# A change to a kernel

A Trainium2 kernel in Tile. Each change is traced through the code before it is run; then its result is given, and at the end why.

## The inputs

From the reference program:

~~~python
D_MODEL = 2048
BATCH = 1
SEQ = 256
DEPTH = 2
HEAD_DIM = 128
MIX_WIDTH = D_MODEL
A_HEADS = 4
A_NOPE = 128
A_ROPE = 64
A_V = 128
Q_LORA_RANK = 448
KV_LORA_RANK = 512
B_HEADS = 6
B_KV_HEADS = 2
B_GROUP = B_HEADS // B_KV_HEADS
GRID_W = 64
C_HEADS = 6
C_BRANCHES = ((128, 1), (512, 4), (2048, 16))
D_FF = 4 * D_MODEL
ROPE_THETA = 10000.0
Q_BLOCK = 128
EPS = 1e-6
NEG_INF = -1e30
IN_SIZES = (Q_LORA_RANK, KV_LORA_RANK, A_ROPE,
            B_HEADS * HEAD_DIM, B_KV_HEADS * HEAD_DIM, B_KV_HEADS * HEAD_DIM,
            C_HEADS * HEAD_DIM, C_HEADS * HEAD_DIM, C_HEADS * HEAD_DIM)
IN_WIDTH = sum(IN_SIZES)
OUT_SIZES = (A_HEADS * A_V, B_HEADS * HEAD_DIM, C_HEADS * HEAD_DIM)
kernel_name = "hymba_style_mla_gqa2d_dilated_encoder"
_drawn_inputs = setup_inputs
def setup_inputs(seed: int = 0) -> dict:
    key = jax.random.key(seed)
    ks = jax.random.split(key, 16)
    f32 = jnp.float32
    def nrm(k, shape, scale):
        return jax.random.normal(k, shape, f32) * scale
    def gain(k, shape):
        return 1.0 + 0.02 * jax.random.normal(k, shape, f32)
    return {
        "x": jax.random.normal(ks[0], (BATCH, SEQ, D_MODEL), f32),
        "ln1_g": gain(ks[1], (DEPTH, D_MODEL)),
        "w_in": nrm(ks[2], (DEPTH, D_MODEL, IN_WIDTH), D_MODEL ** -0.5),
        "g_q_a": gain(ks[3], (DEPTH, Q_LORA_RANK)),
        "w_uq": nrm(ks[4], (DEPTH, Q_LORA_RANK, A_HEADS * (A_NOPE + A_ROPE)), Q_LORA_RANK ** -0.5),
        "g_kv_a": gain(ks[5], (DEPTH, KV_LORA_RANK)),
        "w_ukv": nrm(ks[6], (DEPTH, KV_LORA_RANK, A_HEADS * (A_NOPE + A_V)), KV_LORA_RANK ** -0.5),
        "g_qn_b": gain(ks[7], (DEPTH, HEAD_DIM)),
        "g_kn_b": gain(ks[8], (DEPTH, HEAD_DIM)),
        "g_out": gain(ks[9], (DEPTH, MIX_WIDTH)),
        "w_out": nrm(ks[10], (DEPTH, MIX_WIDTH, D_MODEL), MIX_WIDTH ** -0.5),
        "ln2_g": gain(ks[11], (DEPTH, D_MODEL)),
        "w_ff1": nrm(ks[12], (DEPTH, D_MODEL, D_FF), D_MODEL ** -0.5),
        "w_ff2": nrm(ks[13], (DEPTH, D_FF, D_MODEL), D_FF ** -0.5),
        "ln_f_g": gain(ks[14], (D_MODEL,)),
    }
def setup_inputs(seed=0):
    import zlib
    import numpy as np
    out = dict(_drawn_inputs(seed))
    spreads = {}
    factors = {'g_q_a': 8.0,
     'g_kv_a': 4.593,
     'g_qn_b': 6.376,
     'g_kn_b': 6.73,
     'g_out': 2.99,
     'ln2_g': 3.117,
     'ln_f_g': 2.822}
    for name, (base, spread) in spreads.items():
        noise = np.random.default_rng([zlib.crc32(name.encode()), seed]).standard_normal(out[name].shape)
        drawn = base * np.exp(spread * noise) if base else spread * noise
        out[name] = __import__('jax').numpy.asarray(drawn.astype(out[name].dtype))
    for name, factor in factors.items():
        out[name] = (out[name] * factor).astype(out[name].dtype)
    return out
~~~

## The kernel

This version passes the check below.

~~~python
import math
from collections import defaultdict
from contextlib import ExitStack
import concourse.bass as bass
import concourse.tile as tile
from concourse import mybir
from concourse.masks import make_identity
from concourse._compat import with_exitstack
F32 = mybir.dt.float32
F32R = mybir.dt.float32r
AF = mybir.ActivationFunctionType
ALU = mybir.AluOpType
AX = mybir.AxisListType
PSUM = bass.MemoryType.PSUM
P = 128
T = 256
D = 2048
KT = 16
DEPTH = 2
EPS = 1e-6
NG = 58
HL_BUFS = 5
RAW_BUFS = 5
WARM = 12
def split_chunks(n):
    return [n] if n <= 1024 else [n // 2, n // 2]
GROUP = {"s": 0, "a": 0, "b": 0, "u": 1, "v": 0, "c": 0, "o": 2, "p": 2, "w": 2, "f": 3, "g": 4}
NGROUP = 5
def layer_units():
    names = [f"s{c}" for c in range(4)] + [f"a{m}" for m in range(4, 8)]
    names += ["b0", "b1", "un", "b2", "b3", "ur", "b4", "b5", "uk", "b6", "b7", "uv"]
    names += [f"v{k}" for k in range(8)]
    names += [f"c{m}" for m in range(12)]
    names += [f"o{m}" for m in range(8)]
    names += [f"p{m}" for m in range(8, 16)]
    names += [f"w{j}" for j in range(4)]
    for q in range(4):
        names += [f"f{16 * q + m}" for m in range(16)]
        names += [f"g{16 * q + m}" for m in range(16)]
    cols = {"ur": 1024, "o": 1280, "w": 1536}
    return [(n, cols.get(n, cols.get(n[0], 2048))) for n in names]
UNITS = layer_units()
POS = {n: i for i, (n, _) in enumerate(UNITS)}
X2_ORDER = list(range(8, 16)) + list(range(8))
@with_exitstack
def kernel_body(
    ctx: ExitStack,
    tc: tile.TileContext,
    xin: bass.AP,
    ws: list,
    gains: bass.AP,
    tabs: bass.AP,
    out: bass.AP,
):
    nc = tc.nc
    pe, act, dve, pool, sp = nc.tensor, nc.scalar, nc.vector, nc.gpsimd, nc.sync
    ctx.enter_context(tc.manual_schedule())
    const = ctx.enter_context(tc.tile_pool(name="const", bufs=1))
    sb = ctx.enter_context(tc.tile_pool(name="sb", bufs=1))
    ps = ctx.enter_context(tc.tile_pool(name="ps", bufs=1, space=PSUM))
    uid = [0]
    def nm(s):
        uid[0] += 1
        return f"{s}_{uid[0]}"
    def ring(dt=F32):
        return sb.tile([P, 512], dt, tag="ring", name=nm("ring"), bufs=29)
    def hxt():
        return sb.tile([P, 512], F32R, tag="hx", name=nm("hx"), bufs=16)
    def t1k():
        return sb.tile([P, T], F32, tag="t", name=nm("t"), bufs=6)
    def z2():
        return sb.tile([P, 512], F32, tag="z2", name=nm("z2"), bufs=3)
    def stat(n):
        return sb.tile([P, n], F32, tag=f"st{n}", name=nm("st"), bufs=8)
    def accbank():
        return ps.tile([P, 512], F32, tag="acc", name=nm("acc"), bufs=4)
    def attbank():
        return ps.tile([P, 512], F32, tag="att", name=nm("att"), bufs=3)
    units = [(l,) + u for l in range(DEPTH) for u in UNITS]
    chunks = []
    unit_chunks = []
    off = defaultdict(int)
    for (l, name, n) in units:
        ids = []
        g = l * NGROUP + GROUP[name[0]]
        for c in split_chunks(n):
            ids.append(len(chunks))
            chunks.append((g, off[g], c))
            off[g] += P * c
        unit_chunks.append(ids)
    raw_t, hi_t, lo_t = {}, {}, {}
    loaded = [0]
    splitted = [0]
    def load_to(c):
        while loaded[0] < min(c, len(chunks)):
            k = loaded[0]
            g, o, n = chunks[k]
            t = sb.tile([P, 1024], F32, tag="raw", name=nm("raw"), bufs=RAW_BUFS)
            sp.dma_start(out=t[:, :n], in_=ws[g][o:o + P * n].rearrange("(p n) -> p n", n=n))
            raw_t[k] = t
            loaded[0] += 1
    def split_to(c):
        while splitted[0] < min(c, len(chunks)):
            k = splitted[0]
            load_to(k + 1)
            n = chunks[k][2]
            t = raw_t.pop(k)
            hi = sb.tile([P, 1024], F32R, tag="hi", name=nm("hi"), bufs=HL_BUFS)
            lo = sb.tile([P, 1024], F32R, tag="lo", name=nm("lo"), bufs=HL_BUFS)
            act.activation(out=hi[:, :n], in_=t[:, :n], func=AF.Copy)
            dve.tensor_tensor(out=lo[:, :n], in0=t[:, :n], in1=hi[:, :n].bitcast(F32), op=ALU.subtract)
            hi_t[k], lo_t[k] = hi, lo
            splitted[0] += 1
            load_to(splitted[0] + RAW_BUFS)
    ones = const.tile([P, P], F32, name="ones")
    pool.memset(ones, 1.0)
    small = ps.tile([P, 512], F32, name="small")
    for _ in range(WARM):
        pe.matmul(small[:, :P], ones, ones, start=True, stop=True)
    g_sb = const.tile([P, 2 * NG + 16], F32, name="g_sb")
    act.dma_start(out=g_sb, in_=gains)
    xt = [const.tile([P, 2 * T], F32, name=f"xt{g}") for g in range(8)]
    for g in range(8):
        sp.dma_start(out=xt[g], in_=xin[g])
        load_to(min(g + 1, RAW_BUFS))
    ident = const.tile([P, P], F32, name="ident")
    make_identity(nc, ident)
    nhalf = const.tile([P, 16], F32, name="nhalf")
    pool.memset(nhalf, -0.5)
    def xs(m):
        return xt[m // 2][:, (m % 2) * T:(m % 2 + 1) * T]
    def gcol(l, base, k):
        c = l * NG + base + k
        return g_sb[:, c:c + 1]
    G_LN1, G_LN2, G_OUT, G_QA, G_KVA, G_QN, G_KN = 0, 16, 32, 48, 52, 56, 57
    def scaled_split(dst, src, g):
        act.activation(out=dst[:, :T], in_=src, func=AF.Copy, scale=g)
        dve.scalar_tensor_tensor(out=dst[:, T:], in0=src, scalar=g, in1=dst[:, :T].bitcast(F32),
                                 op0=ALU.mult, op1=ALU.subtract)
    def new_acc():
        return sb.tile([P, T], F32, tag="sacc", name=nm("sacc"), bufs=3)
    def add_sq(acc, src, first, n=P):
        if first:
            pool.tensor_tensor(out=acc[:n], in0=src, in1=src, op=ALU.mult)
            return
        s = sb.tile([P, 512], F32, tag="sq", name=nm("sq"), bufs=2)
        pool.tensor_tensor(out=s[:n, :T], in0=src, in1=src, op=ALU.mult)
        pool.tensor_tensor(out=acc[:n], in0=acc[:n], in1=s[:n, :T], op=ALU.add)
    nsum = [0]
    def sums_tile():
        nsum[0] += 1
        c = 16 * (nsum[0] % 8)
        return small[:, c:c + 16]
    def token_sums(b, col, src):
        for tb in range(2):
            pe.matmul(b[:, col + tb:col + tb + 1], src[:, tb * P:(tb + 1) * P], ones[:, 0:1],
                      start=True, stop=True)
    def rsqrt_mean(sums, n, w):
        ms = stat(w)
        r = stat(w)
        dve.tensor_scalar(out=ms, in0=sums, scalar1=1.0 / n, scalar2=EPS, op0=ALU.mult, op1=ALU.add)
        pool.tensor_tensor(out=r, in0=ms, in1=nhalf[:, :w], op=ALU.pow)
        return r
    def bcast_diag(r):
        d = t1k()
        for i in range(2):
            dve.tensor_scalar(out=d[:, i * P:(i + 1) * P], in0=ident, scalar1=r[:, i:i + 1], scalar2=None,
                              op0=ALU.mult)
        return d
    def bcast_mm(d):
        b = small[:, T:]
        for i in range(2):
            pe.matmul(b[:, i * P:(i + 1) * P], ones, d[:, i * P:(i + 1) * P], start=True, stop=True)
        return b
    def bcast_copy(b):
        t = rb_tile()
        act.activation(out=t, in_=b, func=AF.Copy)
        return t
    def rb_tile():
        return sb.tile([P, T], F32, tag="rb", name=nm("rb"), bufs=3)
    def zevac(acc, dst):
        t = t1k()
        act.activation(out=t, in_=acc[:, T:], func=AF.Copy)
        dve.tensor_tensor(out=dst, in0=acc[:, :T], in1=t, op=ALU.add)
    def resid3(acc, m):
        t = t1k()
        act.activation(out=t, in_=acc[:, T:], func=AF.Copy)
        dve.tensor_tensor(out=xs(m), in0=acc[:, :T], in1=xs(m), op=ALU.add)
        pool.tensor_tensor(out=xs(m), in0=xs(m), in1=t, op=ALU.add)
    def resid(acc, m):
        dve.tensor_tensor(out=xs(m), in0=acc[:, :T], in1=xs(m), op=ALU.add)
        dve.tensor_tensor(out=xs(m), in0=acc[:, T:], in1=xs(m), op=ALU.add)
    sched = defaultdict(list)
    nslots = len(units)
    per_layer = nslots // DEPTH
    slot_pe = {}
    slot_ev = {}
    def wtile(i, t, w=P):
        ids = unit_chunks[i]
        per = chunks[ids[0]][2] // w
        c = ids[t // per]
        o = (t % per) * w
        return hi_t[c][:, o:o + w], lo_t[c][:, o:o + w]
    def mm_tile(i, t0, srcs, acc):
        n = len(srcs)
        for k in range(n):
            h, lo = wtile(i, t0 + k)
            s = srcs[k]
            pe.matmul(acc, h, s, start=k == 0, stop=False)
            pe.matmul(acc[:, T:], lo, s[:, :T], start=False, stop=k == n - 1)
    def layer(l):
        base = l * per_layer
        st = layer_state[l]
        def at(name, pos, f, d=0):
            i = POS[name] if isinstance(name, str) else name
            sched[base + i + d, pos].append(f)
        def define(name, f, e):
            slot_pe[base + POS[name]], slot_ev[base + POS[name]] = f, e
        hx = st["hx"]
        def load_tables():
            st["ta"] = ring()
            act.dma_start(out=st["ta"], in_=tabs[0])
            st["tb"] = ring()
            act.dma_start(out=st["tb"], in_=tabs[1])
        def gain_tables():
            for k, gi in (("tbq", G_QN), ("tbk", G_KN)):
                t = ring()
                dve.tensor_scalar(out=t, in0=st["tb"], scalar1=gcol(l, gi, 0), scalar2=None, op0=ALU.mult)
                st[k] = t
        def rope32(z, tab):
            zc = z.rearrange("p (a t) -> p a t", t=T)
            t1 = z2()
            t2 = z2()
            c = tab[:, 0:T].unsqueeze(1).to_broadcast([P, 2, T])
            s_ = tab[:, T:2 * T].unsqueeze(1).to_broadcast([P, 2, T])
            v1 = t1.rearrange("p (a t) -> p a t", t=T)
            v2 = t2.rearrange("p (a t) -> p a t", t=T)
            for eng, d, s in ((dve, 96, 64), (pool, 0, 32), (pool, 32, 0), (pool, 64, 96)):
                eng.tensor_tensor(out=v2[d:d + 32], in0=zc[s:s + 32], in1=s_[s:s + 32], op=ALU.mult)
            pool.tensor_tensor(out=v1, in0=zc, in1=c, op=ALU.mult)
            return t1, t2
        def rope_add(t1, t2):
            d = ring()
            dve.tensor_tensor(out=d, in0=t1, in1=t2, op=ALU.add)
            return d
        def gemm_acc(name, t0, srcs, acc=None):
            if acc is None:
                acc = accbank()
            mm_tile(base + POS[name], t0, srcs, acc)
            return acc
        at("s1", "post", load_tables)
        at("s3", "post", gain_tables)
        def a_ev(m, acc):
            if m == 0:
                st["cq"], st["ckv"] = [], []
                st["accq"], st["acckv"] = new_acc(), new_acc()
            z = t1k()
            zevac(acc, z)
            d = ring(F32R)
            if m < 4:
                scaled_split(d, z, gcol(l, G_QA, m))
                st["cq"].append(d)
                if m < 3:
                    add_sq(st["accq"], z, m == 0)
                else:
                    add_sq(st["accq"], z[0:64], False, 64)
                    st["kr"] = sb.tile([P, T], F32, tag="kr", name=nm("kr"), bufs=1)
                    dve.tensor_copy(out=st["kr"][64:128], in_=z[64:128])
            else:
                scaled_split(d, z, gcol(l, G_KVA, m - 4))
                st["ckv"].append(d)
                add_sq(st["acckv"], z, m == 4)
        def mk_s(c):
            def f():
                if c == 0:
                    st["accs"] = [accbank() for _ in range(4)]
                for k in range(4):
                    s = hx[4 * c + k]
                    for m in range(4):
                        h, lo = wtile(base + POS[f"s{c}"], 4 * k + m)
                        a = st["accs"][m]
                        pe.matmul(a, h, s, start=c + k == 0, stop=False)
                        pe.matmul(a[:, T:], lo, s[:, :T], start=False, stop=c + k == 6)
            def e():
                if c == 3:
                    for m in range(4):
                        a_ev(m, st["accs"][m])
            define(f"s{c}", f, e)
        def mk_a(m):
            def f():
                st["acc"] = gemm_acc(f"a{m}", 0, hx, attbank() if m < 6 else None)
            define(f"a{m}", f, lambda: a_ev(m, st["acc"]))
        for m in range(4):
            mk_s(m)
            mk_a(4 + m)
        def sums(key, *srcs):
            def f():
                b = st["sum_" + key] = sums_tile()
                for i, s in enumerate(srcs):
                    token_sums(b, 2 * i, s())
            return f
        def diag(key):
            def f():
                st["diag"] = bcast_diag(st[key])
            return f
        def bmm():
            st["bc"] = bcast_mm(st["diag"])
        def bcp(key):
            def f():
                st[key] = bcast_copy(st["bc"])
            return f
        def r1_fin():
            r1 = st["r1"] = rsqrt_mean(st["sum_x"][:, 0:2], D, 2)
            st["r1sq"], st["r1h"] = stat(2), stat(2)
            dve.tensor_tensor(out=st["r1sq"], in0=r1, in1=r1, op=ALU.mult)
            dve.tensor_scalar(out=st["r1h"], in0=r1, scalar1=1.0 / math.sqrt(128), scalar2=None, op0=ALU.mult)
        at("a6", "ext", sums("x", lambda: st["accx"]))
        at("a7", "pre", r1_fin)
        at("a7", "post", diag("r1"))
        at("a7", "ext", bmm)
        at("b0", "pre", bcp("r1b"))
        def kpe():
            z, ta = st["kr"], st["ta"]
            k = ring()
            t1, t2 = t1k(), t1k()
            pool.tensor_tensor(out=t1[64:128], in0=z[64:128], in1=ta[64:128, 0:T], op=ALU.mult)
            dve.tensor_tensor(out=t2[64:96], in0=z[96:128], in1=ta[96:128, T:], op=ALU.mult)
            dve.tensor_tensor(out=t2[96:128], in0=z[64:96], in1=ta[64:96, T:], op=ALU.mult)
            dve.tensor_tensor(out=t1[64:128], in0=t1[64:128], in1=t2[64:128], op=ALU.add)
            dve.tensor_tensor(out=k[64:128, :T], in0=t1[64:128], in1=st["r1b"][64:128], op=ALU.mult)
            act.activation(out=k[0:64, :T], in_=k[64:128, :T], func=AF.Copy)
            st["kpe"] = k
        at("b0", "post", kpe)
        def rq_fin():
            b = st["sum_q"]
            t, r = stat(4), stat(4)
            dve.scalar_tensor_tensor(out=t[:, 0:2], in0=b[:, 0:2], scalar=1.0 / 448, in1=st["r1sq"],
                                     op0=ALU.mult, op1=ALU.mult)
            dve.scalar_tensor_tensor(out=t[:, 2:4], in0=b[:, 2:4], scalar=1.0 / 512, in1=st["r1sq"],
                                     op0=ALU.mult, op1=ALU.mult)
            dve.tensor_scalar(out=t, in0=t, scalar1=EPS, scalar2=None, op0=ALU.add)
            pool.tensor_tensor(out=r, in0=t, in1=nhalf[:, :4], op=ALU.pow)
            st["rq_r"] = r
        def rq_fin2():
            r = st["rq_r"]
            st["rqh"], st["rkv"] = stat(2), stat(2)
            dve.scalar_tensor_tensor(out=st["rqh"], in0=r[:, 0:2], scalar=1.0 / math.sqrt(192), in1=st["r1"],
                                     op0=ALU.mult, op1=ALU.mult)
            dve.tensor_tensor(out=st["rkv"], in0=r[:, 2:4], in1=st["r1"], op=ALU.mult)
        at("b0", "ext", sums("q", lambda: st["accq"], lambda: st["acckv"]))
        at("b1", "pre", rq_fin)
        at("b1", "post", rq_fin2)
        at("b1", "post", diag("rkv"))
        at("b1", "ext", bmm)
        at("un", "pre", bcp("rkvb"))
        def mk_b(m):
            def f():
                st["acc"] = gemm_acc(f"b{m}", 0, hx)
            def e():
                if m == 0:
                    st["bq"] = []
                    st["ssb"] = stat(16)
                if m % 2 == 0:
                    st["zb"] = z2()
                zevac(st["acc"], st["zb"][:, (m % 2) * T:(m % 2 + 1) * T])
            define(f"b{m}", f, e)
        for m in range(8):
            mk_b(m)
        def b_sq():
            s = st["sqb"] = sb.tile([P, 512], F32, tag="sq", name=nm("sq"), bufs=2)
            pool.tensor_tensor(out=s, in0=st["zb"], in1=st["zb"], op=ALU.mult)
        def b_rope(p):
            st["br", p] = rope32(st["zb"], st["tbq"] if p < 3 else st["tbk"])
        def b_rope2(p):
            st["bq"].append(rope_add(*st["br", p]))
        def b_sum_copy(p):
            dve.tensor_copy(out=st["ssb"][:, 4 * p:4 * p + 4], in_=st["sum_b"][:, 0:4])
        for p, name in enumerate(("un", "ur", "uk", "uv")):
            at(name, "pre", b_sq)
            at(name, "mid", lambda p=p: b_rope(p))
            at(name, "mid", lambda p=p: b_rope2(p), 1)
            at(name, "ext", sums("b", lambda: st["sqb"], lambda: st["sqb"][:, T:]))
            at(name, "pre", lambda p=p: b_sum_copy(p), 1)
        def rb_fin():
            ssv = st["ssb"].rearrange("p (h t) -> p h t", t=2)
            t, r = stat(16), stat(16)
            tv = t.rearrange("p (h t) -> p h t", t=2)
            r1sq = st["r1sq"].unsqueeze(1).to_broadcast([P, 8, 2])
            dve.scalar_tensor_tensor(out=tv, in0=ssv, scalar=1.0 / 128, in1=r1sq, op0=ALU.mult, op1=ALU.mult)
            dve.tensor_scalar(out=t, in0=t, scalar1=EPS, scalar2=None, op0=ALU.add)
            pool.tensor_tensor(out=r, in0=t, in1=nhalf[:, :16], op=ALU.pow)
            st["rb_r"] = r
        def rb_fin2():
            rv = st["rb_r"].rearrange("p (h t) -> p h t", t=2)
            r1 = st["r1"].unsqueeze(1)
            rs = st["rbh"] = stat(16)
            rsv = rs.rearrange("p (h t) -> p h t", t=2)
            dve.scalar_tensor_tensor(out=rsv[:, 0:6], in0=rv[:, 0:6], scalar=1.0 / math.sqrt(128),
                                     in1=r1.to_broadcast([P, 6, 2]), op0=ALU.mult, op1=ALU.mult)
            dve.tensor_tensor(out=rsv[:, 6:8], in0=rv[:, 6:8], in1=r1.to_broadcast([P, 2, 2]), op=ALU.mult)
            st["rk0"], st["rk1"] = rs[:, 12:14], rs[:, 14:16]
        def kb_scale(j):
            def f():
                b = bcast_copy(st["bc"])
                k = st["bq"][3][:, j * T:(j + 1) * T]
                pool.tensor_tensor(out=k, in0=k, in1=b, op=ALU.mult)
            return f
        at("v0", "pre", rb_fin)
        at("v0", "post", rb_fin2)
        for j in range(2):
            at(f"v{j}", "post", diag(f"rk{j}"))
            at(f"v{j}", "ext", bmm)
            at(f"v{j + 1}", "pre", kb_scale(j))
        def un_pe():
            st["accs"] = [gemm_acc("un", 4 * h, st["cq"]) for h in range(4)]
        def un_ev(j):
            d = ring()
            for k in range(2):
                zevac(st["accs"][2 * j + k], d[:, k * T:(k + 1) * T])
            st.setdefault("qn", []).append(d)
        def ur_pe():
            st["accs"] = [gemm_acc("ur", 4 * j, st["cq"]) for j in range(2)]
        def ur_ev():
            st["zr"] = z2()
            for k in range(2):
                zevac(st["accs"][k], st["zr"][:, k * T:(k + 1) * T])
        def ur_rope():
            st["qrr"] = rope32(st["zr"], st["ta"])
        def ur_rope2():
            st["qr"] = rope_add(*st["qrr"])
        def uk_pe():
            st["accs"] = [gemm_acc("uk", 4 * h, st["ckv"]) for h in range(4)]
        def uk_ev(j):
            d = ring()
            for k in range(2):
                s = d[:, k * T:(k + 1) * T]
                zevac(st["accs"][2 * j + k], s)
                pool.tensor_tensor(out=s, in0=s, in1=st["rkvb"], op=ALU.mult)
            st.setdefault("kn", []).append(d)
        def v_mm(name, srcs, k0, kt):
            for k in range(4):
                h, lo = wtile(base + POS[name], k, 512)
                s = srcs[k0 + k]
                first, last = k0 + k == 0, k0 + k == kt - 1
                for tb in range(2):
                    a = st["accv"][tb]
                    sh = s[:, tb * P:(tb + 1) * P]
                    sl = s[:, T + tb * P:T + (tb + 1) * P]
                    pe.matmul(a, sh, h, start=first, stop=False)
                    pe.matmul(a, sh, lo, start=False, stop=False)
                    pe.matmul(a, sl, h, start=False, stop=last)
        def v_ev(scale):
            vs = [ring(), ring()]
            for tb in range(2):
                act.activation(out=vs[tb], in_=st["accv"][tb], func=AF.Copy, scale=scale[:, tb:tb + 1])
            return vs
        def uv_pe():
            st["accv"] = [accbank(), accbank()]
            v_mm("uv", st["ckv"], 0, 4)
        def uv_ev():
            st["va"] = v_ev(st["rkv"])
        define("un", un_pe, lambda: un_ev(1))
        at("un", "post", lambda: un_ev(0))
        define("ur", ur_pe, ur_ev)
        define("uk", uk_pe, lambda: uk_ev(1))
        at("uk", "post", lambda: uk_ev(0))
        define("uv", uv_pe, uv_ev)
        at("b4", "mid", ur_rope)
        at("b5", "mid", ur_rope2)
        def mk_v(k):
            def f():
                if k % 4 == 0:
                    st["accv"] = [accbank(), accbank()]
                v_mm(f"v{k}", hx, (k % 4) * 4, 16)
            def e():
                if k % 4 == 3:
                    st.setdefault("v", []).append(v_ev(st["r1"]))
            define(f"v{k}", f, e)
        for k in range(8):
            mk_v(k)
        def c_tables():
            src = ring()
            act.dma_start(out=src, in_=tabs[2])
            st["tc"] = src
            st["mask"] = ring()
            act.dma_start(out=st["mask"], in_=tabs[3])
        def c_tables2():
            st["cc"], st["sc"] = ring(), ring()
            for t, o in ((st["cc"], 0), (st["sc"], T)):
                src = st["tc"][:, o:o + T]
                dve.tensor_copy(out=t[:, :T], in_=src)
                dve.tensor_tensor(out=t[:, T:], in0=src, in1=st["r1b"], op=ALU.mult)
        at("uv", "post", c_tables)
        at("v2", "post", c_tables2)
        def mk_c(m):
            def f():
                st["acc"] = gemm_acc(f"c{m}", 0, hx)
            def e():
                if m == 0:
                    st["cqk"] = []
                if m % 2 == 0:
                    st["zc"] = z2()
                zevac(st["acc"], st["zc"][:, (m % 2) * T:(m % 2 + 1) * T])
            define(f"c{m}", f, e)
        def c_rope():
            z = st["zc"]
            t1, t2 = z2(), z2()
            pool.tensor_tensor(out=t1, in0=z, in1=st["cc"], op=ALU.mult)
            for eng, d, s in ((dve, 0, 64), (pool, 64, 0)):
                eng.tensor_tensor(out=t2[d:d + 64], in0=z[s:s + 64], in1=st["sc"][s:s + 64], op=ALU.mult)
            st["crr"] = t1, t2
        def c_rope2():
            st["cqk"].append(rope_add(*st["crr"]))
        for m in range(12):
            mk_c(m)
        for h in range(6):
            at(POS["c0"] + 2 * h + 2, "pre", c_rope)
            at(POS["c0"] + 2 * h + 2, "post", c_rope2)
        def s_mm(g, h, hs):
            b = hs["s"] = attbank()
            for tb in range(2):
                o = b[:, tb * T:(tb + 1) * T]
                ts_ = slice(tb * P, (tb + 1) * P)
                if g == "A":
                    c0 = (h % 2) * T
                    q = st["qn"][h // 2][:, c0:c0 + T]
                    k = st["kn"][h // 2][:, c0:c0 + T]
                    r0 = (h % 2) * 64
                    qr = st["qr"][r0:r0 + 64, (h // 2) * T:(h // 2 + 1) * T]
                    kr = st["kpe"][r0:r0 + 64, :T]
                    pe.matmul(o, q[:, ts_], k, start=True, stop=False)
                    pe.matmul(o, qr[:, ts_], kr, start=False, stop=True)
                elif g == "B":
                    q = st["bq"][h // 2][:, (h % 2) * T:(h % 2 + 1) * T]
                    k = st["bq"][3][:, (h // 3) * T:(h // 3 + 1) * T]
                    pe.matmul(o, q[:, ts_], k, start=True, stop=True)
                else:
                    qk = st["cqk"][h]
                    pe.matmul(o, qk[:, ts_], qk[:, T:], start=True, stop=True)
        def s_max(g, h, hs):
            p = hs["p"] = sb.tile([P, 512], F32, tag="pp", name=nm("p"), bufs=3)
            b = hs["s"]
            mx, nb = stat(2), stat(2)
            pv, bv = p.rearrange("p (a t) -> p a t", t=T), b.rearrange("p (a t) -> p a t", t=T)
            if g == "C":
                for tb in range(2):
                    dve.scalar_tensor_tensor(out=pv[:, tb], in0=bv[:, tb], scalar=st["r1h"][:, tb:tb + 1],
                                             in1=st["mask"][:, tb * T:(tb + 1) * T], op0=ALU.mult, op1=ALU.add)
                dve.tensor_reduce(out=mx, in_=pv, axis=AX.X, op=ALU.max)
                dve.tensor_scalar(out=nb, in0=mx, scalar1=-1.0, scalar2=None, op0=ALU.mult)
                hs["sc"], hs["src"] = None, p
            else:
                sc = st["rqh"] if g == "A" else st["rbh"][:, 2 * h:2 * h + 2]
                dve.tensor_reduce(out=mx, in_=bv, axis=AX.X, op=ALU.max)
                dve.scalar_tensor_tensor(out=nb, in0=mx, scalar=-1.0, in1=sc, op0=ALU.mult, op1=ALU.mult)
                hs["sc"], hs["src"] = sc, b
            hs["nb"] = nb
        def s_exp(hs):
            den = hs["den"] = stat(2)
            sc = hs["sc"]
            for tb in range(2):
                act.activation(out=hs["p"][:, tb * T:(tb + 1) * T], in_=hs["src"][:, tb * T:(tb + 1) * T],
                               func=AF.Exp, bias=hs["nb"][:, tb:tb + 1],
                               scale=1.0 if sc is None else sc[:, tb:tb + 1], accum_out=den[:, tb:tb + 1])
        def s_norm(hs):
            rec = stat(2)
            dve.reciprocal(out=rec, in_=hs["den"])
            for tb in range(2):
                o = hs["p"][:, tb * T:(tb + 1) * T]
                dve.tensor_scalar(out=o, in0=o, scalar1=rec[:, tb:tb + 1], scalar2=None, op0=ALU.mult)
        def transp(hs):
            b = hs["tb"] = attbank()
            p = hs["p"]
            for kb in range(2):
                for tb in range(2):
                    pe.transpose(b[:, kb * T + tb * P:kb * T + (tb + 1) * P],
                                 p[:, tb * T + kb * P:tb * T + (kb + 1) * P], ident)
        def t_copy(hs):
            t = hs["pt"] = sb.tile([P, 512], F32, tag="pp", name=nm("pt"), bufs=3)
            act.activation(out=t, in_=hs["tb"], func=AF.Copy)
        def pv_mm(g, h, hs):
            b = hs["pv"] = attbank()
            for kb in range(2):
                if g == "A":
                    v = st["va"][kb][:, h * P:(h + 1) * P]
                elif g == "B":
                    v = st["v"][0][kb][:, (h // 3) * P:(h // 3 + 1) * P]
                else:
                    c = 2 + h
                    v = st["v"][c // 4][kb][:, (c % 4) * P:(c % 4 + 1) * P]
                pe.matmul(b[:, :T], v, hs["pt"][:, kb * T:(kb + 1) * T], start=kb == 0, stop=kb == 1)
        def o_ev(g, h, hs):
            o = sb.tile([P, T], F32, tag="o", name=nm("o"), bufs=8)
            act.activation(out=o, in_=hs["pv"][:, :T], func=AF.Copy)
            if h == 0:
                st["o" + g] = []
                st["acc" + g] = new_acc()
            add_sq(st["acc" + g], o, h == 0)
            st["o" + g].append(o)
        heads = [("A", h, POS["b7"] + h) for h in range(4)]
        heads += [("B", h, POS["v2"] + h) for h in range(6)]
        heads += [("C", h, POS["c2"] + 2 * h) for h in range(6)]
        for (g, h, s) in heads:
            hs = {}
            at(s + 2, "ext", lambda g=g, h=h, hs=hs: pv_mm(g, h, hs))
            at(s + 1, "ext", lambda hs=hs: transp(hs))
            at(s, "ext", lambda g=g, h=h, hs=hs: s_mm(g, h, hs))
            at(s + 3, "pre", lambda g=g, h=h, hs=hs: o_ev(g, h, hs))
            at(s + 2, "pre", lambda hs=hs: t_copy(hs))
            at(s + 1, "pre", lambda g=g, h=h, hs=hs: s_max(g, h, hs))
            at(s + 1, "mid", lambda hs=hs: s_exp(hs))
            at(s + 1, "mid", lambda hs=hs: s_norm(hs))
        def grp_fin(g, n):
            st["r" + g] = rsqrt_mean(st["sum_" + g][:, 0:2], n, 2)
        def grp_mix(g, h, kt):
            o = st["o" + g][h]
            dve.scalar_tensor_tensor(out=o, in0=o, scalar=gcol(l, G_OUT, kt), in1=st["rb" + g], op0=ALU.mult,
                                     op1=ALU.mult)
            d = ring(F32R)
            act.activation(out=d[:, :T], in_=o, func=AF.Copy)
            pool.tensor_tensor(out=d[:, T:], in0=o, in1=d[:, :T].bitcast(F32), op=ALU.subtract)
            st.setdefault("mixed", {})[kt] = d
        for (g, name, n, k0, per) in (("A", "v4", 4, 0, 2), ("B", "c2", 6, 4, 2), ("C", "o3", 6, 10, 2)):
            s = POS[name]
            at(s, "ext", sums(g, lambda g=g: st["acc" + g]))
            at(s + 1, "pre", lambda g=g, n=n: grp_fin(g, n * P))
            at(s + 1, "post", diag("r" + g))
            at(s + 1, "ext", bmm)
            at(s + 2, "pre", bcp("rb" + g))
            for h in range(n):
                at(s + 2 + h // per, "post", lambda g=g, h=h, kt=k0 + h: grp_mix(g, h, kt))
        def x_hi(m, nst, gbase, nl):
            if gbase is None:
                return
            d = hxt()
            act.activation(out=d[:, :T], in_=xs(m), func=AF.Copy, scale=gcol(nl, gbase, m))
            nst["hx"].append(d)
        def x_lo(m, nst, gbase, nl):
            if gbase is None:
                return
            d = nst["hx"][m if gbase == G_LN1 else X2_ORDER.index(m)]
            dve.scalar_tensor_tensor(out=d[:, T:], in0=xs(m), scalar=gcol(nl, gbase, m),
                                     in1=d[:, :T].bitcast(F32), op0=ALU.mult, op1=ALU.subtract)
        def x_sq(m, first, nst, gbase):
            if first:
                nst["accx"] = new_acc()
            s = nst["accx"] if first else sb.tile([P, 512], F32, tag="sq", name=nm("sq"), bufs=2)
            act.activation(out=s[:, :T], in_=xs(m), func=AF.Square)
            if not first:
                pool.tensor_tensor(out=nst["accx"], in0=nst["accx"], in1=s[:, :T], op=ALU.add)
            if gbase is None:
                c = DEPTH * NG + m
                dve.tensor_scalar(out=xs(m), in0=xs(m), scalar1=g_sb[:, c:c + 1], scalar2=None, op0=ALU.mult)
        def next_x(name, ms, first, nst, gbase, nl):
            if name is None:
                for m in ms:
                    x_hi(m, nst, gbase, nl)
                for m in ms:
                    x_lo(m, nst, gbase, nl)
                for m in ms:
                    x_sq(m, False, nst, gbase)
                return
            for m in ms:
                at(name, "post", lambda m=m: x_hi(m, nst, gbase, nl), 1)
                at(name, "post", lambda m=m: x_lo(m, nst, gbase, nl), 1)
                at(name, "post", lambda m=m: x_sq(m, first, nst, gbase), 1)
        st2 = {"hx": []}
        def mk_o(m):
            def f():
                st["acc"] = gemm_acc(f"o{m}", 0, [st["mixed"][k] for k in range(10)])
            define(f"o{m}", f, lambda: resid(st["acc"], m))
        def mk_p(m):
            def f():
                st["acc"] = gemm_acc(f"p{m}", 0, [st["mixed"][k] for k in range(16)])
            define(f"p{m}", f, lambda: resid3(st["acc"], m))
            next_x(f"p{m}", [m], m == 8, st2, G_LN2, l)
        def mk_w(j):
            def f():
                st["accs"] = [gemm_acc(f"w{j}", 6 * k, [st["mixed"][10 + c] for c in range(6)]) for k in range(2)]
            def e():
                for k in range(2):
                    (resid if j == 3 else resid3)(st["accs"][k], 2 * j + k)
                if j == 3:
                    next_x(None, [6, 7], False, st2, G_LN2, l)
            define(f"w{j}", f, e)
            if j < 3:
                next_x(f"w{j}", [2 * j, 2 * j + 1], False, st2, G_LN2, l)
        for m in range(8):
            mk_o(m)
        for m in range(8, 16):
            mk_p(m)
        for j in range(4):
            mk_w(j)
        def mk_f(i):
            m = i % 16
            def f():
                st2["acc", m] = gemm_acc(f"f{i}", 0, st2["hx"])
            def ev():
                acc = st2.pop(("acc", m))
                if m == 0:
                    st2["u"] = []
                z = t1k()
                zevac(acc, z)
                dve.scalar_tensor_tensor(out=z, in0=z, scalar=0.0, in1=st2["r2b"], op0=ALU.max, op1=ALU.mult)
                d = ring(F32R)
                act.activation(out=d[:, :T], in_=z, func=AF.Square)
                pool.tensor_tensor(out=z, in0=z, in1=z, op=ALU.mult)
                dve.tensor_tensor(out=d[:, T:], in0=z, in1=d[:, :T].bitcast(F32), op=ALU.subtract)
                st2["u"].append(d)
            if i < 2:
                define(f"f{i}", f, lambda: None)
                at("f2", "post", ev)
            else:
                define(f"f{i}", f, ev)
        def r2_sum():
            st2["sum"] = sums_tile()
            token_sums(st2["sum"], 0, st2["accx"])
        def r2_fin():
            st["r2"] = rsqrt_mean(st2["sum"][:, 0:2], D, 2)
        def r2_cp():
            st2["r2b"] = bcast_copy(st["bc"])
        at("f0", "ext", r2_sum)
        at("f1", "pre", r2_fin)
        at("f1", "post", diag("r2"))
        at("f1", "ext", bmm)
        at("f2", "pre", r2_cp)
        def mk_g(i):
            q, m = divmod(i, 16)
            def f():
                st["acc"] = gemm_acc(f"g{i}", 0, st2["u"])
            nxt = (layer_state[l + 1], G_LN1, l + 1) if l + 1 < DEPTH else (final_state, None, None)
            def e():
                resid(st["acc"], m)
                if i == 63:
                    next_x(None, [m], False, *nxt)
            define(f"g{i}", f, e)
            if 48 <= i < 63:
                next_x(f"g{i}", [m], m == 0, *nxt)
        for i in range(64):
            mk_f(i)
            mk_g(i)
    layer_state = [{"hx": []} for _ in range(DEPTH)]
    final_state = {}
    for l in range(DEPTH):
        layer(l)
    st0 = layer_state[0]
    st0["accx"] = new_acc()
    for m in range(KT):
        d = hxt()
        scaled_split(d, xs(m), gcol(0, G_LN1, m))
        st0["hx"].append(d)
        add_sq(st0["accx"], xs(m), m == 0)
        if m % 2:
            split_to(min((m + 1) // 2, HL_BUFS))
    def run(i, pos):
        for f in sched.pop((i, pos), ()):
            f()
    for i in range(nslots):
        slot_pe[i]()
        run(i, "pre")
        target = unit_chunks[i][0] + HL_BUFS
        if i + 1 < nslots:
            target = max(target, unit_chunks[i + 1][-1] + 1)
        split_to(min(target, splitted[0] + 1))
        run(i, "mid")
        split_to(target)
        run(i, "post")
        slot_ev[i]()
        run(i, "ext")
    assert not sched
    b = sums_tile()
    token_sums(b, 0, final_state["accx"])
    r = rsqrt_mean(b[:, 0:2], D, 2)
    rfb = bcast_copy(bcast_mm(bcast_diag(r)))
    for j in (6, 0, 1, 2, 7, 3, 4, 5):
        vv = xt[j].rearrange("p (a t) -> p a t", t=T)
        eng = pool if j >= 6 else dve
        eng.tensor_tensor(out=vv, in0=vv, in1=rfb.unsqueeze(1).to_broadcast([P, 2, T]), op=ALU.mult)
        q = act if j % 2 else sp
        q.dma_start(out=out[j], in_=xt[j])
def _tables():
    import numpy as np
    def inv(dim):
        e = -np.arange(0, dim, 2, dtype=np.float32) / np.float32(dim)
        return np.power(10000.0, e.astype(np.float64)).astype(np.float32)
    pos = np.arange(T, dtype=np.float32)
    row = np.repeat(np.arange(T // 64, dtype=np.float32), 64)
    col = np.tile(np.arange(64, dtype=np.float32), T // 64)
    p = np.arange(P)
    def cs(ang, second):
        a = ang.astype(np.float64)
        s = np.sin(a)
        s[second] = -s[second]
        return np.concatenate([np.cos(a), s], axis=1).astype(np.float32)
    i64 = inv(64)[p % 32][:, None]
    ta = cs(i64 * pos[None, :], p % 64 >= 32)
    tb = cs(i64 * np.where((p < 64)[:, None], row[None, :], col[None, :]).astype(np.float32), p % 64 >= 32)
    tcc = cs(inv(128)[p % 64][:, None] * pos[None, :], p >= 64)
    i = np.arange(T)[:, None]
    j = np.arange(T)[None, :]
    d = j - i
    cnt = np.zeros((T, T))
    for w, dil in ((128, 1), (512, 4), (2048, 16)):
        cnt += (d % dil == 0) & (np.abs(d) // dil <= w // (2 * dil))
    mk = np.where(cnt > 0, np.log(np.maximum(cnt, 1)), -1e30).astype(np.float32)
    mk = np.concatenate([mk[:P], mk[P:]], axis=1)
    return np.ascontiguousarray(np.stack([ta, tb, tcc, mk]))
def _weights(inp):
    import numpy as np
    parts = [[] for _ in range(DEPTH * NGROUP)]
    def mcols(w, starts, kt):
        blk = [w[:, s:s + P].reshape(kt, P, P).transpose(1, 0, 2).reshape(P, kt * P) for s in starts]
        return np.concatenate(blk, axis=1)
    def put_in(g, a):
        n = a.shape[1]
        o = 0
        for c in split_chunks(n):
            parts[g].append(np.ascontiguousarray(a[:, o:o + c]).reshape(-1))
            o += c
    for l in range(DEPTH):
        win, wuq, wukv = inp["w_in"][l], inp["w_uq"][l], inp["w_ukv"][l]
        wo, f1, f2 = inp["w_out"][l], inp["w_ff1"][l], inp["w_ff2"][l]
        first = np.concatenate([win[:, :448], win[:, 960:1024]], axis=1)
        b_cols = [1024 + P * i for i in range(6)] + [1792, 1920]
        c_cols = [s for h in range(6) for s in (2304 + P * h, 3072 + P * h)]
        vcat = np.concatenate([win[:, 2048:2304], win[:, 3840:4608]], axis=1)
        uq = np.concatenate([wuq, np.zeros((64, wuq.shape[1]), wuq.dtype)], axis=0)
        uqr = np.concatenate([uq[:, h * 192 + 128:h * 192 + 192] for h in range(4)], axis=1)
        uv = np.concatenate([wukv[:, h * 256 + 128:h * 256 + 256] for h in range(4)], axis=1)
        f1p = f1.reshape(KT, P, -1)[X2_ORDER].reshape(D, -1)
        for name, n in UNITS:
            kind = name[0]
            i = int(name[1:]) if kind != "u" else 0
            def put(a, g=l * NGROUP + GROUP[kind]):
                put_in(g, a)
            if kind == "s":
                put(first[i * 512:(i + 1) * 512].reshape(4, P, 512).transpose(1, 0, 2).reshape(P, 2048))
            elif kind == "a":
                put(mcols(win, [448 + P * (i - 4)], 16))
            elif kind == "b":
                put(mcols(win, [b_cols[i]], 16))
            elif kind == "c":
                put(mcols(win, [c_cols[i]], 16))
            elif name == "un":
                put(mcols(uq, [h * 192 for h in range(4)], 4))
            elif name == "ur":
                put(mcols(uqr, [0, P], 4))
            elif name == "uk":
                put(mcols(wukv, [h * 256 for h in range(4)], 4))
            elif name == "uv":
                put(uv.reshape(4, P, 512).transpose(1, 0, 2).reshape(P, 2048))
            elif kind == "v":
                blk = vcat[(i % 4) * 512:(i % 4 + 1) * 512, (i // 4) * 512:(i // 4 + 1) * 512]
                put(blk.reshape(4, P, 512).transpose(1, 0, 2).reshape(P, 2048))
            elif kind == "o":
                put(mcols(wo[:1280], [P * i], 10))
            elif kind == "p":
                put(mcols(wo, [P * i], 16))
            elif kind == "w":
                put(mcols(wo[1280:], [2 * P * i, 2 * P * i + P], 6))
            elif kind == "f":
                put(mcols(f1p, [P * i], 16))
            elif kind == "g":
                q, m = divmod(i, 16)
                put(mcols(f2[q * D:(q + 1) * D], [P * m], 16))
    return [np.concatenate(p) for p in parts]
def _gains(inp):
    import numpy as np
    cols = []
    for l in range(DEPTH):
        cols += [inp["ln1_g"][l].reshape(16, P).T, inp["ln2_g"][l].reshape(16, P).T,
                 inp["g_out"][l].reshape(16, P).T]
        qa = inp["g_q_a"][l]
        cols.append(np.concatenate([qa, np.zeros(64, qa.dtype)]).reshape(4, P).T)
        cols.append(inp["g_kv_a"][l].reshape(4, P).T)
        cols += [inp["g_qn_b"][l].reshape(P, 1), inp["g_kn_b"][l].reshape(P, 1)]
    cols.append(inp["ln_f_g"].reshape(16, P).T)
    return np.ascontiguousarray(np.concatenate(cols, axis=1))
def kernel(**inputs):
    import numpy as np
    import concourse.bacc as bacc
    from concourse.bass_utils import run_bass_kernel_spmd
    inp = {k: np.asarray(v) for k, v in inputs.items()}
    x = inp["x"][0]
    arrays = {
        "xin": np.ascontiguousarray(x.T.reshape(8, 2, P, T).transpose(0, 2, 1, 3).reshape(8, P, 2 * T)),
        "gains": _gains(inp),
        "tabs": _tables(),
    }
    for i, w in enumerate(_weights(inp)):
        arrays[f"w{i}"] = w
    nc = bacc.Bacc("TRN2", target_bir_lowering=False, num_devices=1)
    a = {n: nc.dram_tensor(f"in_{n}_dram", v.shape, mybir.dt.from_np(v.dtype), kind="ExternalInput").ap()
         for n, v in arrays.items()}
    o = nc.dram_tensor("out_0_dram", (8, P, 2 * T), F32, kind="ExternalOutput").ap()
    ws = [a[f"w{i}"] for i in range(DEPTH * NGROUP)]
    with tile.TileContext(nc) as tc:
        kernel_body(tc, a["xin"], ws, a["gains"], a["tabs"], o)
    r = run_bass_kernel_spmd(nc, [{f"in_{n}_dram": v for n, v in arrays.items()}], core_ids=[0])
    o = r.results[0]["out_0_dram"].reshape(8, P, 2, T).transpose(3, 0, 2, 1).reshape(1, T, D)
    return np.ascontiguousarray(o)
~~~

## The check

Each version is built for the chip and then run in the instruction-level simulator with its race detector on. The run must end, and the outputs must be finite and agree with the reference within bounds. A version can fail by a data race, a semaphore race, a deadlock, NaN or inf, wrong values, a read of memory that it has not written, or a refusal by the build. The simulator fills memory that was never written with NaN and refuses most reads of bytes that still belong to an earlier tile. Tile gives a tile its slot at its first write; tiles of one tag take their slots in the order in which the code first writes them, while other ready work may be reordered; a deadlock over slots is found when the kernel is built.

## Change 1, to the kernel above

~~~diff
--- before.py
+++ after.py
@@ -69,7 +69,7 @@
     def t1k():
         return sb.tile([P, T], F32, tag="t", name=nm("t"), bufs=6)
     def z2():
-        return sb.tile([P, 512], F32, tag="z2", name=nm("z2"), bufs=3)
+        return sb.tile([P, 512], F32, tag="z2", name=nm("z2"), bufs=4)
     def stat(n):
         return sb.tile([P, n], F32, tag=f"st{n}", name=nm("st"), bufs=8)
     def accbank():
@@ -229,16 +229,14 @@
                 st[k] = t
         def rope32(z, tab):
             zc = z.rearrange("p (a t) -> p a t", t=T)
-            t1 = z2()
             t2 = z2()
             c = tab[:, 0:T].unsqueeze(1).to_broadcast([P, 2, T])
             s_ = tab[:, T:2 * T].unsqueeze(1).to_broadcast([P, 2, T])
-            v1 = t1.rearrange("p (a t) -> p a t", t=T)
             v2 = t2.rearrange("p (a t) -> p a t", t=T)
             for eng, d, s in ((dve, 96, 64), (pool, 0, 32), (pool, 32, 0), (pool, 64, 96)):
                 eng.tensor_tensor(out=v2[d:d + 32], in0=zc[s:s + 32], in1=s_[s:s + 32], op=ALU.mult)
-            pool.tensor_tensor(out=v1, in0=zc, in1=c, op=ALU.mult)
-            return t1, t2
+            pool.tensor_tensor(out=zc, in0=zc, in1=c, op=ALU.mult)
+            return z, t2
         def rope_add(t1, t2):
             d = ring()
             dve.tensor_tensor(out=d, in0=t1, in1=t2, op=ALU.add)
@@ -378,7 +376,7 @@
         for p, name in enumerate(("un", "ur", "uk", "uv")):
             at(name, "pre", b_sq)
             at(name, "mid", lambda p=p: b_rope(p))
-            at(name, "mid", lambda p=p: b_rope2(p), 1)
+            at(name, "pre", lambda p=p: b_rope2(p), 2)
             at(name, "ext", sums("b", lambda: st["sqb"], lambda: st["sqb"][:, T:]))
             at(name, "pre", lambda p=p: b_sum_copy(p), 1)
         def rb_fin():
@@ -465,8 +463,8 @@
         define("uk", uk_pe, lambda: uk_ev(1))
         at("uk", "post", lambda: uk_ev(0))
         define("uv", uv_pe, uv_ev)
-        at("b4", "mid", ur_rope)
-        at("b5", "mid", ur_rope2)
+        at("b5", "mid", ur_rope)
+        at("b6", "pre", ur_rope2)
         def mk_v(k):
             def f():
                 if k % 4 == 0:
@@ -504,11 +502,11 @@
             define(f"c{m}", f, e)
         def c_rope():
             z = st["zc"]
-            t1, t2 = z2(), z2()
-            pool.tensor_tensor(out=t1, in0=z, in1=st["cc"], op=ALU.mult)
+            t2 = z2()
             for eng, d, s in ((dve, 0, 64), (pool, 64, 0)):
                 eng.tensor_tensor(out=t2[d:d + 64], in0=z[s:s + 64], in1=st["sc"][s:s + 64], op=ALU.mult)
-            st["crr"] = t1, t2
+            pool.tensor_tensor(out=z, in0=z, in1=st["cc"], op=ALU.mult)
+            st["crr"] = z, t2
         def c_rope2():
             st["cqk"].append(rope_add(*st["crr"]))
         for m in range(12):
@@ -590,7 +588,7 @@
                     v = st["v"][c // 4][kb][:, (c % 4) * P:(c % 4 + 1) * P]
                 pe.matmul(b[:, :T], v, hs["pt"][:, kb * T:(kb + 1) * T], start=kb == 0, stop=kb == 1)
         def o_ev(g, h, hs):
-            o = sb.tile([P, T], F32, tag="o", name=nm("o"), bufs=8)
+            o = sb.tile([P, T], F32, tag="o", name=nm("o"), bufs=6)
             act.activation(out=o, in_=hs["pv"][:, :T], func=AF.Copy)
             if h == 0:
                 st["o" + g] = []
~~~

### Trace

1. Hunks in order.
 - `z2()`: tag "z2" goes from 3 to 4 slots of [128, 512] F32.
 - `rope32`: the `t1` tile goes. The cosine product is written over `zc`, and `z, t2` is returned.
 - `b_rope2(p)`: moves from "mid" at +1 to "pre" at +2. It allocates a "ring" tile and appends to `st["bq"]`.
 - `ur_rope`: b4 mid to b5 mid. `ur_rope2`: b5 mid to b6 pre.
 - `c_rope`: `t1` goes. The product is in place over `zc`, now after the two sine products.
 - `o_ev`: tag "o" goes from 8 to 6 slots of [128, 256] F32.

2. Space. "z2" gains 512*4 = 2048 bytes per partition, and "o" loses 2*256*4 = 2048 bytes. The net is zero, so no overflow arises.

3. Arithmetic of `rope32`. Before: t1 = z*c, t2[d] = z[s]*s_[s], and their sum. After: the four sine products are issued first, on dve (96 from 64) and pool (0 from 32, 32 from 0, 64 from 96). Only then does `pool.tensor_tensor(out=zc, in0=zc, in1=c, op=ALU.mult)` run. Every sine product therefore reads the raw z in program order. Input and output of the in-place op are the same access pattern, elementwise, on Pool, all in SBUF. The values are the same.

4. Does another reader need raw z after it is overwritten? `b_sq` reads `st["zb"]` at "pre" of un, ur, uk and uv. `b_rope` runs at "mid" of the same slots, later. The token sums read `st["sqb"]`, a separate tile. For `zr`, only `ur_rope` reads it. For `zc`, only `c_rope` does. No raw reader follows.

5. Is the overwrite ordered after the DVE read of z[64:96]? That is a cross-engine write-after-read on a tracked tile, and Tile's dependency hook emits the semaphore. `rope_add` on DVE then reads a Pool-written z, again a tracked dependency.
 Within Pool there is a finer question: `t2[0:32]` is computed from `zc[32:64]`, and the in-place product after the sine products overwrites zc[32:64]. The Trainium skill's GPSIMD page warns that consecutive Pool instructions are no barrier between Q7 cores, its stated case being a read of what another core wrote. Here the hazard is a write over what another core may still be reading. Tile records WAR dependencies and takes on all semaphores. Whether it emits one between two Pool instructions is not shown. This remains a residual risk rather than a finding.

6. z2 slots, four of them, with slot order b0, b1, un, b2, b3, ur, b4, b5, uk, b6, b7, uv, v0, v1. Allocations:
 #1 zb0 at b0 evacuation; #2 t2 at un mid; #3 zb1 at b2 evacuation; #4 t2 at ur mid; #5 zr at ur evacuation; #6 zb2 at b4 evacuation; #7 t2 (ur_rope) at b5 mid; #8 t2 at uk mid; #9 zb3 at b6 evacuation; #10 t2 at uv mid.
 Last reads: #1 and #2 at b3 pre (un+2); #3 and #4 at b5 pre (ur+2); #5 and #7 at b6 pre; #6 and #8 at b7 pre (uk+2); #9 and #10 at v1 pre (uv+2).

7. Can a first write wait on a later reader? #5 needs #1: b3 pre precedes ur. #6 needs #2: b3 pre precedes b4. #7 needs #3: b5 pre runs before b5 mid. #8 needs #4: b5 pre precedes uk. At that point #5 to #8 are all live, exactly four. #9 needs #5: b6 pre precedes the evacuation in b6. #10 needs #7: b6 pre precedes uv. Each release is earlier in code than the write that takes the slot, so no cycle forms. The "+2 pre" placement for `ur` is the tight one, and "pre" runs before "mid" in the slot loop.

8. The c part. #11 zc at c0 evacuation, after v1 pre. #12 t2 at c2 pre. `c_rope2` at c2 post reads both. Then `slot_ev` of c2 allocates the next zc. Two or three tiles are live. The last pair, h = 5, runs at POS c0+12 = o0. `st["crr"]` holds the old z object before `st["zc"]` is replaced at c2's evacuation. The order holds. In layer 1 the cycle starts with everything released.

9. `rope_add` moved later: do its consumers still find it?
 - `st["qr"]` is written at b6 pre; the first A head `s_mm` is at b7 ext. Present.
 - `bq` is appended in order p = 0, 1, 2, 3 at b3, b5, b7, v1, so `bq[3]` is still the K tile.
 - `kb_scale(0)` is also registered at v1 "pre" and reads `st["bq"][3]`. Would it meet a three-entry list? `sched` keeps call order: the loop `for p, name in enumerate(("un", ...))` registers `b_rope2(3)` before `for j in range(2): ... at(f"v{j + 1}", "pre", kb_scale(j))`. So the append is first, and `kb_scale` multiplies on Pool after the tracked DVE write.
 - B heads begin at v2 ext, after `kb_scale(1)` at v2 pre.
 - `st["bq"] = []` is set at b0's evacuation, before b3. `st["br", p]` is keyed per p and cannot be overwritten.

10. Ring order. Old: bq1, qr, kn0, kn1, bq2, ... New: bq1, kn0, kn1, qr, bq2, ... The other moves cross no ring allocation: b2 and b4 evacuations take none, c_tables and `va` at uv stay between bq2 and bq3, and v0 takes none. qr and both kn are A-head operands last needed by head 3 or earlier, with `s_mm` for it at v1 ext, so the swap changes no meaningful lifetime against 29 slots.

11. "o" with six slots. A: `o_ev` at s+3 with s = b7+h gives v1, v2, v3, v4 pre. B: s = v2+h gives v5, v6, v7, c0, c1, c2 pre. A mix: name "v4", so v6 post frees A0 and A1, and v7 post frees A2 and A3.
 Six are live after B1 (v6 pre). B2 at v7 pre takes A0 (v6 post, earlier). B3 at c0 takes A1. B4 at c1 takes A2 and B5 at c2 takes A3, both freed at v7 post. Six B tiles are then live.
 B mix is at c4, c5, c6 post. C0 at c5 pre takes B0, freed at c4 post. C1 at c7 takes B1. C2 at c9 takes B2 (c5), C3 at c11 takes B3, C4 at o1 and C5 at o3 take B4 and B5 (c6). C mix ends at o7, long before the next layer. No wait points forward.
 Does the ACT write form a cycle with the Pool subtract in `grp_mix`? That subtract depends on an ACT copy issued earlier in the same post, so no.

12. Operand rules. The DVE sine products keep both inputs on one start partition (64 and 64). `rope_add` has both at partition 0. No PSUM operand reaches Pool, since zb, zr and zc are SBUF. No removed name stays in use: `v1` is gone from `rope32` and `t1` from `c_rope`. Nothing fails here.

13. Forecast. The changed tile counts balance the new lifetimes, with tight points at z2 #7 (released by b5 pre just before b5 mid) and B2 at v7 pre. The riskiest new access is the in-place Pool product over z while sine products read it, which closes through program order of the emitted lines and Tile's WAR tracking, apart from the unprinted handling inside Pool. The version is expected to pass.

Verdict before the run: it passes the check (chance of passing: 90 in 100).

### Result

The version passed the check.

## Why change 1 passed

A near version deadlocked:

~~~text
DeadlockException: Deadlock detected!
Tile z2_228_1087 (needed by I-1093, InstTensorTensor from kernel.py::240) is waiting for a slot of tag 'z2' of pool 'sb' (bufs=4); all of that tag's slots are held by z2_216_1023, z2_217_1024, z2_221_1036, z2_229_1088.
Tile raw_236_1137 (needed by I-1138, InstDMACopy from kernel.py::99) is waiting for a slot of tag 'raw' of pool 'sb' (bufs=5); all of that tag's slots are held by raw_205_986, raw_208_992, raw_215_1021, raw_220_1034, raw_227_1085.
[cut]
~~~

From that version to this one:

~~~diff
--- before.py
+++ after.py
@@ -230,14 +230,12 @@
         def rope32(z, tab):
             zc = z.rearrange("p (a t) -> p a t", t=T)
-            t1 = z2()
             t2 = z2()
             c = tab[:, 0:T].unsqueeze(1).to_broadcast([P, 2, T])
             s_ = tab[:, T:2 * T].unsqueeze(1).to_broadcast([P, 2, T])
-            v1 = t1.rearrange("p (a t) -> p a t", t=T)
             v2 = t2.rearrange("p (a t) -> p a t", t=T)
             for eng, d, s in ((dve, 96, 64), (pool, 0, 32), (pool, 32, 0), (pool, 64, 96)):
                 eng.tensor_tensor(out=v2[d:d + 32], in0=zc[s:s + 32], in1=s_[s:s + 32], op=ALU.mult)
-            pool.tensor_tensor(out=v1, in0=zc, in1=c, op=ALU.mult)
-            return t1, t2
+            pool.tensor_tensor(out=zc, in0=zc, in1=c, op=ALU.mult)
+            return z, t2
         def rope_add(t1, t2):
             d = ring()
@@ -466,5 +464,5 @@
         at("uk", "post", lambda: uk_ev(0))
         define("uv", uv_pe, uv_ev)
-        at("b4", "mid", ur_rope)
+        at("b5", "mid", ur_rope)
         at("b6", "pre", ur_rope2)
         def mk_v(k):
@@ -505,9 +503,9 @@
         def c_rope():
             z = st["zc"]
-            t1, t2 = z2(), z2()
-            pool.tensor_tensor(out=t1, in0=z, in1=st["cc"], op=ALU.mult)
+            t2 = z2()
             for eng, d, s in ((dve, 0, 64), (pool, 64, 0)):
                 eng.tensor_tensor(out=t2[d:d + 64], in0=z[s:s + 64], in1=st["sc"][s:s + 64], op=ALU.mult)
-            st["crr"] = t1, t2
+            pool.tensor_tensor(out=z, in0=z, in1=st["cc"], op=ALU.mult)
+            st["crr"] = z, t2
         def c_rope2():
             st["cqk"].append(rope_add(*st["crr"]))
~~~

The z2 ring could most easily have broken. Moving `b_rope2` to `"pre"` at +2 keeps each rope's result live longer, and only four slots exist. The rule, from the code and the message, is that a slot must be freed by a last use that is neither part of the write waiting for it nor behind that write.

In the near version, `ur_rope` ran at b4 mid with two new tiles. By issue order, z2_216 and z2_217 are likely the tiles of the rope at ur mid, read only by the `rope_add` at b5 pre. z2_221 is likely `zr`, and z2_229 the `t2` that `ur_rope` wrote first. The cosine write into `t1`, I-1093, needed a fifth slot, and I-1093 itself still reads `zr`. The waiting raw load is likely a consequence.

Now `pool.tensor_tensor(out=zc, in0=zc, in1=c, op=ALU.mult)` needs no tile, and `at("b5", "mid", ur_rope)` runs after b5 pre has freed the pair. By count in code order (not run), both the in-place product in `rope32` and the move of `ur_rope` are needed to stay within four slots; the `c_rope` edit is not, since `zc` and two new tiles make three. In place at b4 mid, `zb` at b4's evacuation would be a fifth tile; with two tiles at b5 mid, the rope at uk mid would exceed four.

The trace in hindsight. Steps 6 and 7 decided it: the z2 life list, with #7 taken after b5 pre and #5 to #8 filling all four slots, recounts correctly.

Step 8 is false in "Two or three tiles are live": in code order at most two are, `zc` and `t2`, since `c_rope2` at c2 post precedes c2's evacuation.

Step 5 rests on unprinted handling between Pool instructions. Counted from the operand start, core 0 reads z[32:48] for a sine product while core 2 writes z[32:48] in the in-place product, so two cores meet on the same partitions. The pass settles the slots and values in the simulator.

To carry over. When a tile's last read is moved later in a kernel with a fixed ring of slots, list each first write with the read that frees its slot, counting in-place results as held until their own last read. Check in-place Pool operations whose earlier reads start at another partition.
